# A change to a kernel

A Trainium2 kernel in Tile. Each change is traced through the code before it is run; then its result is given, and at the end why.

## The inputs

From the reference program:

~~~python
D_MODEL = 1024
BATCH = 1
SEQ = 1024
DEPTH = 1
HEAD_DIM = 64
CONV_HEADS = 4
ATTN_HEADS = 8
SGU_HEADS = 4
CONV_W = CONV_HEADS * HEAD_DIM
ATTN_W = ATTN_HEADS * HEAD_DIM
SGU_W = SGU_HEADS * HEAD_DIM
D_MIX = CONV_W + ATTN_W + SGU_W
D_IN_PROJ = 3 * CONV_W + 3 * ATTN_W + 2 * SGU_W
CONV_WIDTH = 3
Q_BLOCK = 128
CHUNK = 128
D_FF = 4 * D_MODEL
PLE_DIM = 256
EPS = 1e-6
kernel_name = "hybrid_conv_stickbreak_sgu_block"
_drawn_inputs = setup_inputs
def setup_inputs(seed: int = 0) -> dict:
    key = jax.random.key(seed)
    ks = jax.random.split(key, 17)
    def nrm(k, shape, scale):
        return jax.random.normal(k, shape, jnp.float32) * scale
    def gain(k, shape):
        return 1.0 + 0.05 * jax.random.normal(k, shape, jnp.float32)
    return {
        "x": nrm(ks[0], (BATCH, SEQ, D_MODEL), 1.0),
        "p": nrm(ks[1], (DEPTH, BATCH, SEQ, PLE_DIM), 1.0),
        "norm1_g": gain(ks[2], (DEPTH, D_MODEL)),
        "w_in": nrm(ks[3], (DEPTH, D_MODEL, D_IN_PROJ), D_MODEL ** -0.5),
        "conv_w": nrm(ks[4], (DEPTH, CONV_WIDTH, CONV_W), CONV_WIDTH ** -0.5),
        "q_norm_g": gain(ks[5], (DEPTH, HEAD_DIM)),
        "k_norm_g": gain(ks[6], (DEPTH, HEAD_DIM)),
        "sgu_norm_g": gain(ks[7], (DEPTH, SGU_W)),
        "sgu_w": nrm(ks[8], (DEPTH, SGU_HEADS, CHUNK, CHUNK), CHUNK ** -0.5),
        "sgu_b": gain(ks[9], (DEPTH, SGU_HEADS, CHUNK)),
        "w_out": nrm(ks[10], (DEPTH, D_MIX, D_MODEL), D_MIX ** -0.5),
        "norm2_g": gain(ks[11], (DEPTH, D_MODEL)),
        "w_ff1": nrm(ks[12], (DEPTH, D_MODEL, D_FF), D_MODEL ** -0.5),
        "w_ff2": nrm(ks[13], (DEPTH, D_FF, D_MODEL), D_FF ** -0.5),
        "norm3_g": gain(ks[14], (DEPTH, D_MODEL)),
        "w_ple_gate": nrm(ks[15], (DEPTH, D_MODEL, D_MODEL), D_MODEL ** -0.5),
        "w_ple_proj": nrm(ks[16], (DEPTH, PLE_DIM, D_MODEL), PLE_DIM ** -0.5),
    }
def setup_inputs(seed=0):
    import zlib
    import numpy as np
    out = dict(_drawn_inputs(seed))
    spreads = {}
    factors = {'q_norm_g': 5.839, 'k_norm_g': 5.822, 'sgu_norm_g': 5.89, 'sgu_b': 4.35, 'norm3_g': 35.417}
    for name, (base, spread) in spreads.items():
        noise = np.random.default_rng([zlib.crc32(name.encode()), seed]).standard_normal(out[name].shape)
        drawn = base * np.exp(spread * noise) if base else spread * noise
        out[name] = __import__('jax').numpy.asarray(drawn.astype(out[name].dtype))
    for name, factor in factors.items():
        out[name] = (out[name] * factor).astype(out[name].dtype)
    return out
~~~

## The kernel

This version passes the check below.

~~~python
from contextlib import ExitStack
import concourse.bass as bass
import concourse.tile as tile
from concourse import mybir
from concourse._compat import with_exitstack
F32 = mybir.dt.float32
F32R = mybir.dt.float32r
AF = mybir.ActivationFunctionType
ALU = mybir.AluOpType
AX = mybir.AxisListType
P = 128
T = 1024
D = 1024
KT = D // P
HT = 512
HD = 64
PLE = 256
FT = 16
EPS = 1e-6
STAGES = 7
WBUFS = 20
SLOTS = 56
LATE = {"w": 22, "raw": 4, "sum": 6, "tmp": 12, "R": 2}
KC = 8
WARM = 8
UNITS = [(0, 3), (3, 3), (6, 2)]
@with_exitstack
def hybrid_block(ctx: ExitStack, tc: tile.TileContext, a: dict):
    nc = tc.nc
    PSUM = bass.MemoryType.PSUM
    const = ctx.enter_context(tc.tile_pool(name="const", bufs=1))
    small = ctx.enter_context(tc.tile_pool(name="small", bufs=4))
    sp = ctx.enter_context(tc.tile_pool(name="sp", bufs=SLOTS))
    dram = ctx.enter_context(tc.tile_pool(name="dram", bufs=1, space=bass.MemoryType.DRAM))
    front = ExitStack()
    wp = front.enter_context(tc.tile_pool(name="wp", bufs=WBUFS))
    stp = front.enter_context(tc.tile_pool(name="stp", bufs=STAGES))
    tp = front.enter_context(tc.tile_pool(name="tp", bufs=6))
    ps_mm = front.enter_context(tc.tile_pool(name="ps_mm", bufs=2, space=PSUM))
    ps_z = front.enter_context(tc.tile_pool(name="ps_z", bufs=2, space=PSUM))
    ps_tr = front.enter_context(tc.tile_pool(name="ps_tr", bufs=3, space=PSUM))
    ps_av = front.enter_context(tc.tile_pool(name="ps_av", bufs=1, space=PSUM))
    n_of = [0]
    def name(s):
        n_of[0] += 1
        return f"{s}_{n_of[0]}"
    def slot(s, dt=F32, shape=(P, HT)):
        return sp.tile(list(shape), dt, tag="slot", name=name(s))
    def stage(src, cols=HT, queue=nc.sync):
        t = stp.tile([P, HT], F32, tag="stage", name=name("stage"))[:, :cols]
        queue.dma_start(t, src)
        return t
    def pair(s, shape=(P, HT)):
        return slot(s + "_hi", F32R, shape), slot(s + "_lo", F32R, shape)
    def halves(s, dt=F32, shape=(P, HT)):
        return [slot(s, dt, shape) for _ in range(2)]
    def tmp(s, dt=F32, shape=(P, HT)):
        return tp.tile(list(shape), dt, tag="tmp", name=name(s))
    def half_tmp(s, dt=F32):
        return tp.tile([P, 256], dt, tag="half", name=name(s), bufs=3)
    def bank(pool, s):
        return pool.tile([P, HT], F32, tag=pool.name, name=name(s))
    av_bank = bank(ps_av, "av")
    av_of, turn_of = [0], [0]
    def wide_bank(s):
        turn_of[0] ^= 1
        return bank((ps_mm, ps_z)[turn_of[0]], s)
    half = [slice(0, HT), slice(HT, T)]
    def block(t):
        return t // 4, slice(t % 4 * P, (t % 4 + 1) * P)
    ones = const.tile([P, P], F32, name="ones")
    nc.gpsimd.memset(ones, 1.0)
    warm = bank(ps_tr, "warm")
    for _ in range(WARM):
        nc.tensor.matmul(warm[:, :P], ones, ones, start=True, stop=True)
    ident = const.tile([P, P], F32, name="ident")
    nc.gpsimd.memset(ident, 0.0)
    nc.gpsimd.affine_select(out=ident, in_=ident, pattern=[[-1, P]], base=0,
                            channel_multiplier=1, compare_op=ALU.not_equal, fill=1.0)
    mhalf = const.tile([P, 8], F32, name="mhalf")
    nc.gpsimd.memset(mhalf, -0.5)
    def load_const(key, shape):
        t = const.tile(list(shape), F32, name=f"c_{key}")
        nc.gpsimd.dma_start(t, a[key])
        return t
    g1 = load_const("g1", [P, KT])
    g2 = load_const("g2", [P, KT])
    g3 = load_const("g3", [P, KT])
    gq = load_const("gq", [P, 1])
    gk = load_const("gk", [P, 1])
    def split(src, hi, lo, scale=None, low=nc.vector):
        if scale is None:
            nc.scalar.copy(hi, src)
            low.tensor_tensor(out=lo, in0=src, in1=hi, op=ALU.subtract)
        else:
            nc.scalar.activation(hi, src, AF.Copy, scale=scale)
            nc.vector.scalar_tensor_tensor(out=lo, in0=src, scalar=scale, in1=hi,
                                           op0=ALU.mult, op1=ALU.subtract)
    def load_w(src, cols, low=nc.vector):
        st = stage(src, cols)
        hi = wp.tile([P, 384], F32R, tag="w", name=name("whi"))
        lo = wp.tile([P, 384], F32R, tag="w", name=name("wlo"))
        split(st, hi[:, :cols], lo[:, :cols], low=low)
        return hi, lo
    def load_units(src):
        out = []
        for u0, n in UNITS:
            hi, lo = load_w(src[:, u0 * P:(u0 + n) * P], n * P)
            out += [(hi[:, i * P:(i + 1) * P], lo[:, i * P:(i + 1) * P]) for i in range(n)]
        return out
    def product(ps, terms, first=True, last=True):
        for i, ((lh, ll), (rh, rl)) in enumerate(terms):
            nc.tensor.matmul(ps, lh, rh, start=first and i == 0, stop=False)
            nc.tensor.matmul(ps, lh, rl, start=False, stop=False)
            nc.tensor.matmul(ps, ll, rh, start=False, stop=last and i == len(terms) - 1)
    def cols(parts, sl):
        return parts[0][:, sl], parts[1][:, sl]
    def power_mhalf(out, in_, n):
        nc.gpsimd.tensor_tensor(out=out, in0=in_, in1=mhalf[:, :n], op=ALU.pow)
    def square_sum(acc, src, first, eng=nc.gpsimd):
        if first:
            nc.scalar.activation(acc, src, AF.Square)
        else:
            sq = tmp("sq")
            nc.scalar.activation(sq, src, AF.Square)
            eng.tensor_tensor(out=acc, in0=acc, in1=sq, op=ALU.add)
    def mean_square(acc, s):
        ps = bank(ps_tr, "ms_ps")
        for t in range(4):
            nc.tensor.matmul(ps[:, 2 * t:2 * t + 2], acc[:, t * P:(t + 1) * P], ones[:, :2],
                             start=True, stop=True)
        ms = small.tile([P, 4], F32, tag=f"ms{s}", name=name("ms"), bufs=1)
        nc.vector.tensor_scalar(out=ms, in0=ps.rearrange("p (t two) -> p t two", two=2)[:, :4, 0],
                                scalar1=1.0 / D, scalar2=EPS, op0=ALU.mult, op1=ALU.add)
        r = small.tile([P, 4], F32, tag=f"r{s}", name=name("r"), bufs=1)
        power_mhalf(r, ms, 4)
        return ms, r
    def spread(r, R):
        diag = slot("diag", shape=(P, 4, P))
        nc.vector.tensor_tensor(
            out=diag, in0=ident.unsqueeze(1).broadcast_to([P, 4, P]),
            in1=r.unsqueeze(2).broadcast_to([P, 4, P]), op=ALU.mult)
        ps = bank(ps_tr, "R_ps")
        nc.tensor.matmul(ps, ones, diag.rearrange("p t c -> p (t c)"), start=True, stop=True)
        nc.scalar.copy(R, ps)
        return R
    def root_spread(acc, s, R):
        return spread(mean_square(acc, s)[1], R)
    S1 = halves("S1")
    xn = [[None, None] for _ in range(KT)]
    ms1e, r1, r1h = [], [], []
    def normalize(h):
        for k in range(KT):
            xt = stage(a["xT"][k * P:(k + 1) * P, half[h]])
            xn[k][h] = pair("xn")
            split(xt, *xn[k][h], scale=g1[:, k:k + 1])
            square_sum(S1[h], xt, k == 0, nc.vector)
            yield 1
    def root(h):
        ms, r = mean_square(S1[h], f"1{h}")
        r1h.append(r)
        nc.vector.tensor_scalar_mul(ms, ms, EPS)
        for t in range(4):
            ms1e.append(ms[:, t:t + 1])
            r1.append(r[:, t:t + 1])
    attn_scope = ExitStack()
    at = attn_scope.enter_context(tc.tile_pool(name="at", bufs=2))
    lo_p, hi_p = slice(0, HD), slice(HD, P)
    emitted, waiting = [0], []
    def later(units, piece):
        waiting.append((emitted[0] + units, piece))
    def stream(*gens):
        for g in gens:
            for units in g:
                emitted[0] += units
                yield units
                while waiting and waiting[0][0] <= emitted[0]:
                    units = waiting.pop(0)[1]()
                    emitted[0] += units
                    yield units
        while waiting:
            yield waiting.pop(0)[1]()
    def take(gen, units):
        while units > 0:
            got = next(gen, None)
            if got is None:
                return
            units -= got
            yield got
    def weave(first, first_total, second, second_total):
        done = [0, 0]
        while True:
            if done[0] * second_total <= done[1] * first_total:
                got = next(first, None)
                if got is None:
                    return
                done[0] += got
            else:
                done[1] += next(second, 1000)
    w_sums = dram.tile([4, 512, 2048], F32, name="w_sums")
    PIECES = 4
    PASSES = [((0, "A21"), (2, "A11")), ((1, "A11"), (3, "A12")), ((0, "+A22"), (2, "+A21")),
              ((1, "+S1"), (3, "+S2"))]
    LAG = {"A": 0, "+A": 1, "+S1": 2, "+S2": 3}
    def block_sums(i, behind):
        with tc.issue_after(behind.ins):
            for to, what in PASSES[i % 4]:
                piece = i // 4 - LAG[what if what[:2] == "+S" else what[:-2]]
                if not 0 <= piece < PIECES:
                    continue
                of, rows = what[-3:].strip("+"), slice(piece * P, (piece + 1) * P)
                if of[0] == "S":
                    src = w_sums[int(of[1]) - 1]
                else:
                    src = a["w_ff2"][2 * (int(of[1]) - 1) + int(of[2]) - 1]
                    src = src.rearrange("c j p n -> (c j p n)").rearrange("(r n) -> r n", n=2048)
                if what[0] == "+":
                    nc.gpsimd.dma_start(w_sums[to, rows], src[rows], accum_op=ALU.add,
                                        max_dma_last_dim=2048)
                else:
                    nc.gpsimd.dma_start(w_sums[to, rows], src[rows])
    last_pool = [None]
    heads = {}
    y_dram = dram.tile([6, 2, P, HT], F32, name="y_dram")
    def project(pr):
        wk = [load_w(a["w_qkv"][pr, k], 384, nc.gpsimd if pr and k % 2 == 0 else nc.vector)
              for k in range(KT)]
        QS = [[None, None], [None, None]]
        KH = [[None, None], [None, None]]
        KL = [None, None]
        V = [None] * 4
        low_q = [None, None]
        heads[pr] = QS, KH, KL, V, low_q
        for t in range(KT):
            th, ts = block(t)
            if t % 4 == 0:
                KL[th] = slot("KL", F32R)
                KH[0][th] = slot("KH", F32R)
                QS[0][th] = slot("QS", F32R)
                low_q[th] = slot("q_lo", F32R)
                QS[1][th] = slot("QS", F32R)
                KH[1][th] = slot("KH", F32R)
            ps = bank(ps_mm, "qkv_ps")[:, :384]
            for k0 in range(0, KT, 2):
                product(ps, [(cols(xn[k][th], ts), wk[k]) for k in (k0, k0 + 1)],
                        k0 == 0, k0 == KT - 2)
                yield 18
            sq = half_tmp("qk_sq")
            nc.scalar.activation(sq, ps[:, :256], AF.Square)
            ss = small.tile([P, 4], F32, tag="ss", name=name("ss"))
            nc.vector.tensor_reduce(out=ss, in_=sq.rearrange("p (h d) -> p h d", d=HD),
                                    axis=AX.X, op=ALU.add)
            nc.vector.tensor_scalar(out=ss, in0=ss, scalar1=1.0 / HD, scalar2=ms1e[t],
                                    op0=ALU.mult, op1=ALU.add)
            rs = small.tile([P, 4], F32, tag="rs", name=name("rs"))
            power_mhalf(rs, ss, 4)
            if t % 2 == 0:
                qk = tp.tile([P, 2, 256], F32, tag="qk", name=name("qk"), bufs=2)
            nc.vector.tensor_tensor(
                out=qk[:, t % 2].rearrange("p (h d) -> p h d", d=HD),
                in0=ps[:, :256].rearrange("p (h d) -> p h d", d=HD),
                in1=rs.unsqueeze(2).broadcast_to([P, 4, HD]), op=ALU.mult)
            if t % 2 == 0:
                V[t // 2] = slot("V", F32R, (P, 2, 2, 2, HD))
            v = V[t // 2][:, t % 2]
            split(ps[:, 256:].rearrange("p (h d) -> p h d", d=HD), v[:, :, 0], v[:, :, 1], scale=r1[t])
            if t % 2 == 1:
                later(72, lambda t=t, qk=qk: turn_qk(heads[pr], t, qk))
    def turn_qk(head, t, qk):
        QS, KH, KL, _, low_q = head
        th = t // 4
        tr = bank(ps_tr, "qk_tr")
        for i in range(2):
            for j in range(2):
                o = j * 256 + i * P
                nc.tensor.transpose(tr[:, o:o + P], qk[:, i, j * P:(j + 1) * P], ident)
        ws = slice((t % 4 - 1) * P, (t % 4 + 1) * P)
        split(tr[:, :256], QS[0][th][:, ws], low_q[th][:, ws], scale=gq)
        split(tr[:, 256:], KH[0][th][:, ws], KL[th][:, ws], scale=gk)
        if t % 4 == 3:
            nc.scalar.copy(KH[1][th][hi_p], KH[0][th][hi_p])
            nc.scalar.copy(KH[1][th][lo_p], KH[0][th][hi_p])
            nc.scalar.copy(KH[0][th][hi_p], KH[0][th][lo_p])
            nc.vector.tensor_copy(QS[1][th][hi_p], QS[0][th][hi_p])
            nc.vector.tensor_copy(QS[1][th][lo_p], low_q[th][hi_p])
            nc.vector.tensor_copy(QS[0][th][hi_p], low_q[th][lo_p])
        return 8
    PROJECT = KT * 72 + 32
    def attend(pr):
        QS, KH, KL, V, _ = heads[pr]
        yb = halves("y_b")
        weights = {}
        def stick(hh, g):
            own = slice(hh * HD, (hh + 1) * HD)
            weights[hh, g] = []
            for t in (2 * g, 2 * g + 1):
                W = (t + 1) * P
                th, ts = block(t)
                diag = slice(t * P, W)
                rem = at.tile([P, T], F32, tag="rem", name=name("rem"), bufs=3)
                wt = at.tile([P, T], F32, tag="wt", name=name("wt"), bufs=4)
                for kh in reversed(range(th + 1)):
                    n = min(HT, W - kh * HT)
                    ks = slice(kh * HT, kh * HT + n)
                    z = bank(ps_z, "z")[:, :n]
                    nc.tensor.matmul(z, QS[hh][th][:, ts], KH[hh][kh][:, :n],
                                     start=True, stop=False)
                    nc.tensor.matmul(z, QS[hh][th][own, ts], KL[kh][own, :n],
                                     start=False, stop=True)
                    nc.scalar.activation(rem[:, ks], z, AF.Sigmoid, scale=-HD ** -0.5)
                    nc.scalar.activation(wt[:, ks], z, AF.Sigmoid, scale=HD ** -0.5)
                for buf, fill in ((rem, 1.0), (wt, 0.0)):
                    last_pool[0] = nc.gpsimd.affine_select(
                        out=buf[:, diag], in_=buf[:, diag], pattern=[[-1, P]], base=0,
                        channel_multiplier=1, compare_op=ALU.is_gt, fill=fill)
                back = rem[:, :W][:, ::-1]
                nc.vector.tensor_tensor_scan(out=back, data0=back, data1=back, initial=1.0,
                                             op0=ALU.mult, op1=ALU.bypass)
                (nc.vector if t in (3, 5, 7) else nc.gpsimd).tensor_tensor(
                    out=wt[:, :W - 1], in0=wt[:, :W - 1], in1=rem[:, 1:W], op=ALU.mult)
                weights[hh, g].append(wt)
                yield 2 * (t + 1) + 10
        def gather(hh, g):
            own = slice(hh * HD, (hh + 1) * HD)
            wts = weights.pop((hh, g))
            av_of[0] ^= 1
            av = av_bank[:, av_of[0] * 256:(av_of[0] + 1) * 256]
            def turn(j):
                tr = bank(ps_tr, "w_tr")
                n = 0
                parts = []
                for kb in (2 * j, 2 * j + 1):
                    first = 0 if kb <= 2 * g else 1
                    parts.append((kb, n, first))
                    for i in range(first, 2):
                        nc.tensor.transpose(tr[:, n:n + P], wts[i][:, kb * P:(kb + 1) * P], ident)
                        n += P
                hi, lo = tmp("wT_hi", F32R), tmp("wT_lo", F32R)
                split(tr[:, :n], hi[:, :n], lo[:, :n])
                return parts, hi, lo, n // P
            turned = []
            for j in range(-2, g + 1):
                if j + 2 <= g:
                    turned.append(turn(j + 2))
                    yield 2 * turned[-1][3] + 10
                if j < 0:
                    continue
                parts, hi, lo, _ = turned.pop(0)
                for kb, o, first in parts:
                    m = 256 - first * P
                    lhs = V[kb // 2][:, kb % 2, hh].rearrange("p two d -> p (two d)")
                    for part in (hi, lo):
                        nc.tensor.matmul(av[:, first * P:], lhs, part[:, o:o + m],
                                         start=kb == 0 and part is hi,
                                         stop=kb == 2 * g + 1 and part is lo)
                yield 8
            low = half_tmp("av_lo")
            nc.scalar.copy(low[:HD], av[HD:])
            nc.vector.tensor_tensor(out=yb[g // 2][own, (g % 2) * 256:(g % 2 + 1) * 256],
                                    in0=av[:HD], in1=low[:HD], op=ALU.add)
            if hh == 1 and g % 2 == 0:
                nc.sync.dma_start(y_dram[pr, g // 2], yb[g // 2])
        steps = [(0, g) for g in range(4)] + [(1, g) for g in reversed(range(4))]
        yield from stick(*steps[0])
        for i, step in enumerate(steps):
            if i + 1 < len(steps):
                yield from stick(*steps[i + 1])
            block_sums(8 * pr + i, last_pool[0])
            yield from gather(*step)
    ATTEND = 2 * (72 + 8 * 10 + 72 + 10 * 10 + 80)
    gs_b = const.tile([P, 256], F32, name="gs_b")
    nc.gpsimd.dma_start(gs_b, a["sgu_g"].partition_broadcast(P))
    sgb = load_const("sgu_b", [P, 4])
    cw = load_const("conv_w", [P, 2, 3])
    def gating():
        wsT = slot("wsT", shape=(P, 4, P))
        nc.sync.dma_start(wsT, a["sgu_wT"])
        nc.gpsimd.affine_select(out=wsT, in_=wsT, pattern=[[0, 4], [1, P]], base=0,
                                channel_multiplier=-1, compare_op=ALU.is_ge, fill=0.0)
        ws = pair("ws", (P, 4, P))
        split(wsT, *ws)
        wk = vu_parts
        def mix(th, vp, vu):
            turned = [slot("y_c") for _ in range(2)]
            for j in range(2):
                ps = bank(ps_tr, "sv").rearrange("p (g n) -> p g n", g=2)
                yc = tmp("yc", shape=(P, 4, 2, HD))
                for i in range(2):
                    g = 2 * j + i
                    product(ps[:, i], [((ws[0][:, g], ws[1][:, g]), (vp[0][:, g], vp[1][:, g]))])
                    for c in range(2):
                        nc.vector.scalar_tensor_tensor(
                            out=yc[:, 2 * c:2 * c + 2, i],
                            in0=ps[:, i, c * P:(c + 1) * P].rearrange("p (t e) -> p t e", e=HD),
                            scalar=sgb[:, g:g + 1], in1=vu[c][:, :, 256 + g * HD:256 + (g + 1) * HD],
                            op0=ALU.add, op1=ALU.mult)
                later(30 + 20 * j, lambda j=j, yc=yc: turn_c(th, j, yc, turned[j]))
            return 24
        def turn_c(th, j, yc, y):
            tr = bank(ps_tr, "c_tr")
            for t in range(4):
                nc.tensor.transpose(tr[:, t * P:(t + 1) * P],
                                    yc[:, t].rearrange("p g e -> p (g e)"), ident)
            nc.scalar.copy(y, tr)
            nc.sync.dma_start(y_dram[4 + j, th], y)
            return 8
        for t in range(KT):
            th, ts = block(t)
            ps = wide_bank("vu_ps")
            for k in range(KT):
                product(ps, [(cols(xn[k][th], ts), wk[k])], k == 0, k == KT - 1)
                yield 12
            if t % 4 == 0:
                root(th)
                yield 1
            if t % 4 == 0:
                vp = [at.tile([P, 4, 4 * HD], F32R, tag="rem", name=name("vn"), bufs=3)
                      for _ in range(2)]
                vus = []
            if t % 2 == 0:
                vus.append(at.tile([P, 2, HT], F32, tag="wt", name=name("vu"), bufs=4))
            vu = vus[-1][:, t % 2]
            nc.scalar.activation(vu, ps, AF.Gelu, scale=r1[t])
            v = vu[:, :256]
            v4 = v.rearrange("p (g e) -> p g e", e=HD)
            sq = half_tmp("v_sq")
            nc.scalar.activation(sq, v, AF.Square)
            ss = small.tile([P, 4], F32, tag="vss", name=name("vss"))
            nc.vector.tensor_reduce(out=ss, in_=sq.rearrange("p (g e) -> p g e", e=HD),
                                    axis=AX.X, op=ALU.add)
            nc.vector.tensor_scalar(out=ss, in0=ss, scalar1=1.0 / HD, scalar2=EPS,
                                    op0=ALU.mult, op1=ALU.add)
            rs = small.tile([P, 4], F32, tag="vrs", name=name("vrs"))
            power_mhalf(rs, ss, 4)
            nc.vector.tensor_tensor(out=v4, in0=v4, in1=rs.unsqueeze(2).broadcast_to([P, 4, HD]),
                                    op=ALU.mult)
            nc.vector.tensor_tensor(out=v, in0=v, in1=gs_b, op=ALU.mult)
            here = slice(t % 4 * HD, (t % 4 + 1) * HD)
            split(v4, vp[0][:, :, here], vp[1][:, :, here])
            if t % 4 == 3:
                later(250, lambda th=th, vp=vp, vu=vus: mix(th, vp, vu))
    y_a = []
    def convolve():
        R1 = [spread(r, slot("R1")) for r in r1h]
        yield 32
        for i in range(2):
            u = halves("cv_u")
            acc = halves("cv_acc")
            y_a.append(acc)
            for which in ("c", "h", "b"):
                wu = load_units(a["w_conv"]["chb".index(which) * 2 + i])
                for h in range(2):
                    ps = bank(ps_mm, "cv_ps")
                    for k in range(KT):
                        product(ps, [(wu[k], xn[k][h])], k == 0, k == KT - 1)
                        yield 12
                    if which == "c":
                        nc.vector.tensor_tensor(out=u[h], in0=ps, in1=R1[h], op=ALU.mult)
                    elif which == "h":
                        nc.vector.tensor_tensor(out=u[h], in0=ps, in1=u[h], op=ALU.mult)
                        nc.gpsimd.tensor_tensor(out=u[h], in0=u[h], in1=R1[h], op=ALU.mult)
                        nc.scalar.activation(acc[h], u[h], AF.Copy, scale=cw[:, i, 2:3])
                        for back in (1, 2):
                            w = cw[:, i, 2 - back:3 - back]
                            spans = [(u[h][:, :HT - back], acc[h][:, back:])]
                            if h:
                                spans.append((u[0][:, HT - back:], acc[1][:, :back]))
                            for src, dst in spans:
                                nc.vector.scalar_tensor_tensor(out=dst, in0=src, scalar=w, in1=dst,
                                                               op0=ALU.mult, op1=ALU.add)
                        nc.gpsimd.tensor_tensor(out=acc[h], in0=acc[h], in1=R1[h], op=ALU.mult)
                    else:
                        nc.vector.tensor_tensor(out=acc[h], in0=ps, in1=acc[h], op=ALU.mult)
    CONVOLVE = 6 * 2 * KT * 12
    pp_dram = dram.tile([KT, P, T], F32, name="pp_dram")
    p_parts = [[None, None], [None, None]]
    wple = []
    for h in range(2):
        for k in range(2):
            st = stage(a["pT"][k * P:(k + 1) * P, half[h]])
            if h == 0:
                wple.append([load_w(a["w_ple_proj"][k * P:(k + 1) * P, :384], 384)])
            p_parts[k][h] = pair("p")
            split(st, *p_parts[k][h])
    for c0, n in UNITS[1:]:
        for k in range(2):
            wple[k].append(load_w(a["w_ple_proj"][k * P:(k + 1) * P, c0 * P:(c0 + n) * P], n * P))
    vu_parts = []
    first_half = normalize(0)
    for n in range(KT):
        next(first_half)
        st = stage(a["w_vu"][n])
        vu_parts.append(pair("vu"))
        split(st, *vu_parts[n])
        pp = at.tile([P, T], F32, tag="wt", name=name("pp"), bufs=4)
        for h in range(2):
            ps = wide_bank("pp_ps")
            product(ps, [(cols(wple[k][n // 3], slice(n % 3 * P, (n % 3 + 1) * P)), p_parts[k][h])
                         for k in range(2)])
            (nc.vector.tensor_copy if h else nc.scalar.copy)(pp[:, half[h]], ps)
        nc.gpsimd.dma_start(pp_dram[n], pp)
    for _ in normalize(1):
        pass
    alone = stream(gating(), project(0))
    fill = stream(project(1), project(2), project(3), convolve())
    for _ in alone:
        pass
    for pr in range(4):
        while waiting:
            emitted[0] += waiting.pop(0)[1]()
        weave(attend(pr), ATTEND, fill, PROJECT if pr < 3 else CONVOLVE * 0.72)
    y = [[], []]
    def bring(h):
        i = len(y[h])
        src = stage(y_dram[i, h]) if i < 6 else y_a[i - 6][h]
        y[h].append(pair("y"))
        split(src, *y[h][-1])
    def early_units(src):
        out = []
        for i in range(2):
            st = stage(src[:, i * HT:(i + 1) * HT])
            parts = pair("wo")
            split(st, *parts)
            out += [cols(parts, slice(k * P, (k + 1) * P)) for k in range(4)]
        return out
    first_wu = {}
    for i in range(7):
        bring(0)
        if i in (2, 4):
            first_wu[2 * i - 4] = early_units(a["w_out"][2 * i - 4])
        for _ in take(fill, CONVOLVE * 0.28 / 7):
            pass
    for _ in fill:
        pass
    bring(0)
    y_parts = y
    attn_scope.close()
    front.close()
    late = ctx.enter_context(tc.tile_pool(name="late", bufs=1, reuse_waits="tile"))
    ps = ctx.enter_context(tc.tile_pool(name="ps", bufs=8, space=PSUM, reuse_waits="tile"))
    def late_slot(tag, s, dt=F32):
        return late.tile([P, HT], dt, tag=tag, name=name(s), bufs=LATE[tag])
    def late_bank(s):
        return ps.tile([P, HT], F32, tag="ps", name=name(s))
    def fetch(src, tag="raw"):
        t = late_slot(tag, "raw")
        nc.sync.dma_start(t, src)
        return t
    def two_parts(src, make):
        hi, lo = make("hi"), make("lo")
        split(src, hi, lo)
        return hi, lo
    def w_pair(src):
        return two_parts(fetch(src), lambda s: late_slot("w", f"w_{s}", F32R))
    def unit(parts, k):
        return cols(parts, slice(k * P, (k + 1) * P))
    def plain_units(src):
        parts = [w_pair(src[:, i * HT:(i + 1) * HT]) for i in range(2)]
        return [unit(parts[k // 4], k % 4) for k in range(KT)]
    OPERAND = {1: "A11", 2: "A12", 4: "A22", 5: "S1", 6: "S2", 7: "S3", 3: "S4"}
    def w_block(key, of, *at):
        return a[key][(2 * (int(of[1]) - 1) + int(of[2]) - 1, *at)]
    def down_operand(p, c, j):
        of = OPERAND[p]
        if of[0] == "A":
            return w_block("w_ff2", of, c, j)
        s = w_sums[int(of[1]) - 1].rearrange("r n -> (r n)")
        return s.rearrange("(c j p n) -> c j p n", j=4, p=P, n=2 * HT)[c, j]
    def subtract(eng, out, x, y):
        return eng.tensor_tensor(out=out, in0=x, in1=y, op=ALU.subtract)
    def add(eng, out, x, y):
        return eng.tensor_tensor(out=out, in0=x, in1=y, op=ALU.add)
    def token_sums(b11, b12, b21, b22, eng, t1, t2, t3, t4):
        subtract(eng, t1, b11, b12)
        add(eng, t2, b22, t1)
        subtract(eng, t3, b22, b12)
        subtract(eng, t4, t2, b21)
    def run(bank, w, b, first, last):
        for k, ((lh, ll), (rh, rl)) in enumerate(zip(w, b, strict=True)):
            for i, (l, r) in enumerate(((lh, rh), (lh, rl), (ll, rh))):
                nc.tensor.matmul(bank, l, r, start=first and k == 0 and i == 0,
                                 stop=k == len(b) - 1 and i == 2, skip_group_check=True)
    UP = (1, 6, 5, 7, 2, 3, 4)
    FIRST = (1, 2, 6, 5, 7, 3, 4)
    raw_of, up_pairs = {}, {}
    def load_up(q, to, of):
        tag = "sum" if to[0] == "S" else "raw"
        raw_of[q, to] = fetch(w_block("w_ff1", of, q), tag)
    def add_up(q, to, of):
        src = raw_of[q, of] if of[0] == "S" else w_block("w_ff1", of, q)
        nc.gpsimd.dma_start(raw_of[q, to], src, accum_op=ALU.add)
    def pair_up(q, p):
        parts = two_parts(raw_of[q, OPERAND[p]], lambda s: late_slot("w", f"w_{s}", F32R))
        up_pairs[q, p] = [unit(parts, k) for k in range(4)]
    events = []
    for q in range(FT):
        base = 7 * (q - 1)
        events += [(base + at, what, q, *args) for at, what, *args in (
            (-6, load_up, "S1", "A21"), (-4, add_up, "S1", "A22"),
            (-4.1, load_up, "S2", "A11"), (-2, add_up, "S2", "S1"),
            (-1.1, load_up, "S3", "A11"), (1, add_up, "S3", "A21"),
            (0.1, load_up, "S4", "A12"), (2.1, add_up, "S4", "S2"),
            (-2.1, load_up, "A11", "A11"),
            (-1.2 if q == 0 else 2, load_up, "A12", "A12"), (4, load_up, "A22", "A22"))]
        for k, p in enumerate(UP if q else FIRST):
            events.append((base + k + (0.5 if q else 2.5), pair_up, q, p))
    events.sort(key=lambda e: e[0])
    def supply(until):
        while events and events[0][0] < until:
            _, what, *args = events.pop(0)
            what(*args)
    S2 = [late_slot("R", "S2") for _ in range(2)]
    h_dram = dram.tile([KT, 2, P, HT], F32, name="h_dram")
    hg = [[None, None] for _ in range(KT)]
    hn = {p: [None] * 4 for p in range(1, 8)}
    R2 = S2
    def late_squares(acc, src, first, by_dma=False):
        if first:
            nc.scalar.activation(acc, src, AF.Square)
            return
        sq = late_slot("tmp", "sq")
        nc.scalar.activation(sq, src, AF.Square)
        if by_dma:
            nc.gpsimd.dma_start(acc, sq, accum_op=ALU.add)
        else:
            add(nc.gpsimd, acc, acc, sq)
    def root_of(acc, s):
        ps_ms = late_bank("ms_ps")
        for t in range(4):
            nc.tensor.matmul(ps_ms[:, 2 * t:2 * t + 2], acc[:, t * P:(t + 1) * P], ones[:, :2],
                             start=True, stop=True)
        ms = small.tile([P, 4], F32, tag=f"ms{s}", name=name("ms"), bufs=1)
        nc.vector.tensor_scalar(out=ms, in0=ps_ms.rearrange("p (t two) -> p t two", two=2)[:, :4, 0],
                                scalar1=1.0 / D, scalar2=EPS, op0=ALU.mult, op1=ALU.add)
        r = small.tile([P, 4], F32, tag=f"r{s}", name=name("r"), bufs=1)
        power_mhalf(r, ms, 4)
        diag = late_slot("tmp", "diag").rearrange("p (t c) -> p t c", c=P)
        nc.vector.tensor_tensor(
            out=diag, in0=ident.unsqueeze(1).broadcast_to([P, 4, P]),
            in1=r.unsqueeze(2).broadcast_to([P, 4, P]), op=ALU.mult)
        return diag
    def spread_root(diag, R):
        bank_r = late_bank("R_ps")
        nc.tensor.matmul(bank_r, ones, diag.rearrange("p t c -> p (t c)"), start=True, stop=True)
        nc.scalar.copy(R, bank_r)
    def hn_pair(src):
        return two_parts(src, lambda s: slot(f"hn_{s}", F32R))
    for h in range(2):
        for n in (0, 4, 1, 5, 2, 6, 3, 7):
            if h == 1:
                if n == 4:
                    diag = root_of(S2[0], "20")
                elif n == 5:
                    spread_root(diag, R2[0])
                supply({6: -11, 3: -8, 7: -4.4}.get(n, -100))
            wu = first_wu[n] if h == 0 and n in first_wu else plain_units(a["w_out"][n])
            xt = fetch(a["xT"][n * P:(n + 1) * P, half[h]], "sum")
            o_ps = late_bank("o_ps")
            product(o_ps, [(wu[k], y_parts[h][k]) for k in range(KT)])
            if h == 0:
                i = len(y_parts[1])
                src = fetch(y_dram[i, 1], "sum") if i < 6 else y_a[i - 6][1]
                y_parts[1].append(two_parts(src, lambda s: late_slot("w", f"y_{s}", F32R)))
            t = hg[n][h] = late_slot("tmp", "h")
            evicted = add(nc.vector, t, o_ps, xt)
            nc.gpsimd.dma_start(h_dram[n, h], t)
            late_squares(S2[h], t, n == 0, True)
            nc.scalar.activation(t, t, AF.Copy, scale=g2[:, n:n + 1])
            j = n % 4
            if h == 0:
                hn[1 if n < 4 else 2][j] = hn_pair(t)
            elif n >= 4:
                b11, b12, b21 = hg[j][0], hg[j][1], hg[n][0]
                t2 = late_slot("tmp", "t2")
                token_sums(b11, b12, b21, t, nc.vector, b11, t2, b12, b21)
                for p, src in ((6, t2), (5, b11), (7, b12), (3, t), (4, b21)):
                    hn[p][j] = hn_pair(src)
    f_dram = dram.tile([FT, 7, P, HT], F32, name="f_dram")
    def squared(t, src, h, bound):
        nc.vector.scalar_tensor_tensor(out=t, in0=src, scalar=0.0, in1=R2[h], op0=bound, op1=ALU.mult)
        nc.scalar.activation(t, t, AF.Square)
    stores = []
    with tc.issue_after(evicted.ins):
        supply(0)
    for i in range(FT):
        slots = iter(range(7 * i, 7 * i + 7))
        def product_up(bank, p, first, last):
            slot_no = next(slots)
            run(bank, up_pairs.pop((i, p)), hn[p], first, last)
            supply(slot_no + 1)
            if stores:
                to, t = stores.pop(0)
                nc.sync.dma_start(to, t)
        ba, bb, bc, bd = (late_bank("f_ps") for _ in range(4))
        product_up(ba, 1, True, False)
        v = late_slot("tmp", "v")
        nc.scalar.copy(v, ba)
        if i == 0:
            product_up(ba, 2, False, True)
            diag = root_of(S2[1], "21")
        product_up(bb, 6, True, True)
        if i == 0:
            spread_root(diag, R2[1])
        subtract(nc.vector, v, v, bb)
        product_up(bd, 5, True, False)
        f22 = late_slot("tmp", "f")
        add(nc.vector, f22, bd, v)
        product_up(bc, 7, True, False)
        add(nc.vector, f22, bc, f22)
        squared(f22, f22, 1, ALU.min)
        if i:
            product_up(ba, 2, False, True)
        f11 = late_slot("tmp", "f")
        squared(f11, ba, 0, ALU.max)
        product_up(bd, 3, False, True)
        f12 = late_slot("tmp", "f")
        add(nc.vector, f12, bd, v)
        squared(f12, f12, 1, ALU.max)
        product_up(bc, 4, False, True)
        f21 = v
        add(nc.vector, f21, bc, v)
        squared(f21, f21, 0, ALU.min)
        t1, t2, t4 = (late_slot("tmp", s) for s in ("t1", "t2", "t4"))
        t3 = f12
        token_sums(f11, f12, f21, f22, nc.gpsimd, t1, t2, t3, t4)
        stores += [(f_dram[i, p - 1], t) for p, t in
                   ((3, f22), (1, f11), (2, f21), (5, t1), (6, t2), (7, t3), (4, t4))]
    for to, t in stores:
        nc.sync.dma_start(to, t)
    h_res = [[None, None] for _ in range(KT)]
    u_sum = [None] * 4
    h3 = [[None, None] for _ in range(KT)]
    S3 = [late_slot("R", "S3") for _ in range(2)]
    R3 = S3
    DOWN = (1, 5, 2, 3, 6, 7, 4)
    CHUNKS = FT // KC
    steps = [(c, p, j) for c in range(CHUNKS) for p in DOWN for j in range(4)]
    def f_pairs():
        for c in range(CHUNKS):
            for p in DOWN:
                for k in range(KC):
                    t = fetch(f_dram[c * KC + k, p - 1], "sum")
                    yield (c, p), two_parts(t, lambda s: slot(f"f_{s}", F32R))
    f_of, f_made = {}, f_pairs()
    def make_f(n):
        for _ in range(n):
            made = next(f_made, None)
            if made:
                f_of.setdefault(made[0], []).append(made[1])
    def down_parts():
        for c, p, j in steps:
            src = down_operand(p, c, j)
            parts = [w_pair(src[:, i * HT:(i + 1) * HT]) for i in range(KC // 4)]
            yield [unit(parts[k // 4], k % 4) for k in range(KC)]
    w_of, w_made = [], down_parts()
    make_f(KC)
    w_of.append(next(w_made))
    d_bank = {}
    MATE = {2: 1, 3: 5, 4: 7}
    def residual(n, h):
        if h_res[n][h] is None:
            h_res[n][h] = slot("h")
            nc.sync.dma_start(h_res[n][h], h_dram[n, h])
        return h_res[n][h]
    def finish(n, h):
        late_squares(S3[h], h_res[n][h], not seen[h])
        seen[h] = True
    seen = [False, False]
    for s, (c, p, j) in enumerate(steps):
        bank = d_bank.pop((MATE[p], j)) if p in MATE else late_bank("d_ps")
        if p in (1, 5, 7):
            d_bank[p, j] = bank
        w_of.append(next(w_made, None))
        make_f(KC // 4)
        run(bank, w_of.pop(0), f_of[c, p], p not in MATE, p not in (1, 5, 7))
        last = c == CHUNKS - 1
        if p == 1:
            if c == 0:
                u_sum[j] = slot("u")
                nc.scalar.copy(u_sum[j], bank)
            else:
                add(nc.vector, u_sum[j], u_sum[j], bank)
        elif p == 6:
            subtract(nc.vector, u_sum[j], u_sum[j], bank)
            if last:
                add(nc.vector, h_res[j][1], h_res[j][1], u_sum[j])
                finish(j, 1)
                for h in range(2):
                    t = residual(j + 4, h)
                    subtract(nc.vector, t, t, u_sum[j])
        elif p in (2, 3):
            t = residual(j, p - 2)
            add(nc.vector, t, t, bank)
            if last and p == 2:
                finish(j, 0)
        else:
            h = 0 if p == 4 else 1
            t = residual(j + 4, h)
            subtract(nc.vector, t, t, bank)
            if last and p != 5:
                finish(j + 4, h)
    for n, h in [(j + 4 * i, h) for i, h in ((0, 0), (0, 1), (1, 1), (1, 0)) for j in range(4)]:
        h3[n][h] = pair("h3")
        split(h_res[n][h], *h3[n][h], scale=g3[:, n:n + 1])
    diag = root_of(S3[1], "31")
    def gated(n, h, g_ps, c):
        gt = late_slot("tmp", "gt")[:, c]
        nc.vector.tensor_tensor(out=gt, in0=g_ps, in1=R3[h][:, c], op=ALU.mult)
        nc.scalar.activation(gt, gt, AF.Sigmoid)
        nc.vector.tensor_tensor(out=gt, in0=gt, in1=pps[n, h][:, c], op=ALU.mult)
        ot = late_slot("tmp", "ot")[:, c]
        nc.vector.tensor_tensor(out=ot, in0=gt, in1=h_res[n][h][:, c], op=ALU.add)
        queue = nc.sync if n >= KT - 2 else nc.gpsimd
        queue.dma_start(a["out"][n * P:(n + 1) * P, half[h]][:, c], ot)
    pps, undone = {}, []
    for n0 in range(0, KT, 2):
        wus = [plain_units(a["w_ple_gate"][n]) for n in (n0, n0 + 1)]
        for n, h in [(n, h) for h in (1, 0) for n in (n0, n0 + 1)]:
            pps[n, h] = fetch(pp_dram[n][:, half[h]], "sum")
            last = n == KT - 1 and h == 0
            for c in (slice(0, 256), slice(256, HT)) if last else (slice(0, HT),):
                g_ps = late_bank("g_ps")[:, c]
                product(g_ps, [(wus[n - n0][k], cols(h3[k][h], c)) for k in range(KT)])
                undone.append((n, h, g_ps, c))
                if n == 0:
                    if h == 0:
                        diag = root_of(S3[0], "30")
                    continue
                if n == 1:
                    spread_root(diag, R3[h])
                while undone:
                    gated(*undone.pop(0))
def kernel(**inputs):
    import numpy as np
    import concourse.bacc as bacc
    from concourse.bass_utils import run_bass_kernel_spmd
    i = {k: np.asarray(v) for k, v in inputs.items()}
    w_in = i["w_in"][0]
    q0, k0, v0, u0, s0 = 768, 1280, 1792, 2304, 2560
    def per_k(w):
        return w.reshape(-1, P, w.shape[1])
    def blocks(w):
        n = w.shape[1] // P
        return w.reshape(KT, P, n, P).transpose(2, 1, 0, 3).reshape(n, P, KT * P)
    def quad_blocks(w, j, k):
        r = w.reshape(2, -1, k, P, 2, j, P).transpose(4, 0, 1, 5, 3, 2, 6)
        return r.reshape(4, -1, j, P, k * P)
    def column(g):
        return g.reshape(-1, P).T
    qkv = [np.concatenate([w_in[:, o + pr * P:o + (pr + 1) * P] for o in (q0, k0, v0)], axis=1)
           for pr in range(4)]
    arrays = {
        "xT": i["x"][0].T,
        "pT": i["p"][0, 0].T,
        "g1": column(i["norm1_g"][0]),
        "g2": column(i["norm2_g"][0]),
        "g3": column(i["norm3_g"][0]),
        "gq": np.concatenate([i["q_norm_g"][0]] * 2)[:, None],
        "gk": np.concatenate([i["k_norm_g"][0]] * 2)[:, None],
        "w_qkv": np.stack([per_k(w) for w in qkv]),
        "w_vu": per_k(np.concatenate([w_in[:, s0:], w_in[:, u0:s0]], axis=1)),
        "w_conv": np.concatenate([blocks(w_in[:, 256:512]), blocks(w_in[:, 512:768]),
                                  blocks(w_in[:, :256])]),
        "conv_w": i["conv_w"][0].reshape(3, 2, P).transpose(2, 1, 0),
        "sgu_g": i["sgu_norm_g"][0],
        "sgu_wT": i["sgu_w"][0].transpose(2, 0, 1),
        "sgu_b": i["sgu_b"][0].T,
        "w_out": blocks(np.concatenate([i["w_out"][0][256:], i["w_out"][0][:256]])),
        "w_ff1": quad_blocks(i["w_ff1"][0], FT, 4)[:, 0],
        "w_ff2": quad_blocks(i["w_ff2"][0], 4, KC),
        "w_ple_gate": blocks(i["w_ple_gate"][0]),
        "w_ple_proj": i["w_ple_proj"][0],
    }
    arrays = {k: np.ascontiguousarray(v) for k, v in arrays.items()}
    nc = bacc.Bacc("TRN2", target_bir_lowering=False, num_devices=1)
    a = {k: nc.dram_tensor(f"in_{k}", v.shape, F32, kind="ExternalInput").ap()
         for k, v in arrays.items()}
    a["out"] = nc.dram_tensor("out_T", (D, T), F32, kind="ExternalOutput").ap()
    with tile.TileContext(nc, schedule_with_timeline_sim=True) as tc:
        hybrid_block(tc, a)
    r = run_bass_kernel_spmd(nc, [{f"in_{k}": v for k, v in arrays.items()}], core_ids=[0])
    return np.ascontiguousarray(r.results[0]["out_T"].T)[None]
~~~

## The check

Each version is built for the chip and then run in the instruction-level simulator with its race detector on. The run must end, and the outputs must be finite and agree with the reference within bounds. A version can fail by a data race, a semaphore race, a deadlock, NaN or inf, wrong values, a read of memory that it has not written, or a refusal by the build. The simulator fills memory that was never written with NaN and refuses most reads of bytes that still belong to an earlier tile. Tile gives a tile its slot at its first write; tiles of one tag take their slots in the order in which the code first writes them, while other ready work may be reordered; a deadlock over slots is found when the kernel is built.

## Change 1, to the kernel above

~~~diff
--- before.py
+++ after.py
@@ -603,7 +603,9 @@
             (-2.1, load_up, "A11", "A11"),
             (-1.2 if q == 0 else 2, load_up, "A12", "A12"), (4, load_up, "A22", "A22"))]
         for k, p in enumerate(UP if q else FIRST):
-            events.append((base + k + (0.5 if q else 2.5), pair_up, q, p))
+            events.append((base + k + 0.5 if q else -0.9 + k / 10 if k else -3.5, pair_up, q, p))
+    events = [(max(at, -0.95) if args[0] == 1 or args[1] in ("A12", "A22") else at, what, *args)
+              for at, what, *args in events]
     events.sort(key=lambda e: e[0])
     def supply(until):
         while events and events[0][0] < until:
@@ -647,12 +649,13 @@
         return two_parts(src, lambda s: slot(f"hn_{s}", F32R))
     for h in range(2):
         for n in (0, 4, 1, 5, 2, 6, 3, 7):
+            end = h == 1 and n in (3, 7)
             if h == 1:
-                if n == 4:
+                if n == 1:
                     diag = root_of(S2[0], "20")
-                elif n == 5:
+                elif n == 2:
                     spread_root(diag, R2[0])
-                supply({6: -11, 3: -8, 7: -4.4}.get(n, -100))
+                supply({4: -12, 1: -10, 5: -8, 2: -6, 6: -4, 7: -3}.get(n, -100))
             wu = first_wu[n] if h == 0 and n in first_wu else plain_units(a["w_out"][n])
             xt = fetch(a["xT"][n * P:(n + 1) * P, half[h]], "sum")
             o_ps = late_bank("o_ps")
@@ -664,8 +667,14 @@
             t = hg[n][h] = late_slot("tmp", "h")
             evicted = add(nc.vector, t, o_ps, xt)
             nc.gpsimd.dma_start(h_dram[n, h], t)
-            late_squares(S2[h], t, n == 0, True)
-            nc.scalar.activation(t, t, AF.Copy, scale=g2[:, n:n + 1])
+            if end:
+                g = late_slot("tmp", "hg")
+                nc.scalar.activation(g, t, AF.Copy, scale=g2[:, n:n + 1])
+                late_squares(S2[h], t, False, True)
+                t = hg[n][h] = g
+            else:
+                late_squares(S2[h], t, n == 0, True)
+                nc.scalar.activation(t, t, AF.Copy, scale=g2[:, n:n + 1])
             j = n % 4
             if h == 0:
                 hn[1 if n < 4 else 2][j] = hn_pair(t)
@@ -680,6 +689,7 @@
         nc.vector.scalar_tensor_tensor(out=t, in0=src, scalar=0.0, in1=R2[h], op0=bound, op1=ALU.mult)
         nc.scalar.activation(t, t, AF.Square)
     stores = []
+    supply(-0.85)
     with tc.issue_after(evicted.ins):
         supply(0)
     for i in range(FT):
@@ -699,10 +709,10 @@
             product_up(ba, 2, False, True)
             diag = root_of(S2[1], "21")
         product_up(bb, 6, True, True)
+        subtract(nc.vector, v, v, bb)
+        product_up(bd, 5, True, False)
         if i == 0:
             spread_root(diag, R2[1])
-        subtract(nc.vector, v, v, bb)
-        product_up(bd, 5, True, False)
         f22 = late_slot("tmp", "f")
         add(nc.vector, f22, bd, v)
         product_up(bc, 7, True, False)
~~~

### Trace

1. Hunks in order.
 - Events: the q=0 `pair_up` times change, and a rebuild clamps q=1 events and "A12"/"A22" events to at least -0.95. Touches tags raw, sum, w.
 - h==1 loop: `root_of(S2[0], "20")` moves from n=4 to n=1, `spread_root` from n=5 to n=2, with new `supply` bounds. Touches tmp, ps, `S2[0]`.
 - n in (3, 7) at h=1: a new tmp tile `g` holds the scaled value instead of scaling `t` in place.
 - `supply(-0.85)` is inserted before the `issue_after` block.
 - i=0 of the up loop: `spread_root(diag, R2[1])` moves behind `product_up(bd, 5)`.

2. How do the new times parse? `base + k + 0.5 if q else -0.9 + k / 10 if k else -3.5` gives, for q≥1, base+k+0.5 as before. For q=0 it gives -3.5 for k=0 and -0.8, -0.7, -0.6, -0.5, -0.4, -0.3 for k=1..6, with p = 1; 2, 6, 5, 7, 3, 4.
 In the rebuild `args[0]` is q. `args[1]` is a name, or the integer p, which never equals "A12". For q≥2 the A12 and A22 times are positive and unchanged.

3. Sorted events, q=0 (base -7): load S1 -13; load S2 -11.1; add S1 -11; load A11 -9.1; add S2 -9; load S3 -8.1; load S4 -6.9; add S3 -6; add S4 -4.9; pair 1 -3.5.
 At -0.95, ties keep list order because the sort key is only the time: A12(0), A22(0), then q=1 load S1, add S1, load S2, add S2 (+S1), load S3, load A11. Next come pairs 2, 6, 5, 7, 3, 4 of q=0, then load S4(1) at 0.1.
 Does any event read a `raw_of` entry before it exists? Pair 2 needs A12(0), loaded at -0.95; pair 4 needs A22(0), likewise; pair 3 needs S4, complete at -4.9. Add S2(1) reads S1(1), loaded and added to just before it. No KeyError and no early value.

4. Emission points at h=1, order 0,4,1,5,2,6,3,7:
 - n=4 (-12): load S1.
 - n=1 (-10): load S2, add S1.
 - n=5 (-8): load A11, add S2, load S3.
 - n=2 (-6): load S4; add S3 at exactly -6 is not below the bound.
 - n=6 (-4): add S3, add S4.
 - n=7 (-3): pair 1.
 After the loop, `supply(-0.85)` emits the whole -0.95 group, and `supply(0)` emits the six other pairs. `up_pairs.pop((0, p))` therefore finds all seven. For i=1, pair k is at k+0.5 and is emitted by `supply(k+1)` during i=0, ahead of its product.

5. Tag sum, 6 slots. From n=2 on, S1..S4(0) hold four and two remain for `xt` of n=2, 6, 3, 7. Each `xt` is freed by its eviction add, which waits on no later sum tile.
 After the loop S1(1) and S2(1) take the two that `xt` leaves. S3(1) would be a seventh live tile. Does it deadlock? Its load, printed before pairs 6 and 5, must wait until a q=0 sum is released.
 Pair 6 needs S2(0), complete since n=6 (its other reader, add S4, is also emitted there), and two w slots behind pair 2. Pair 2 needs A12(0), a raw tile coded before S3(1). None of these needs S3(1) or a later sum tile; they are ready work that may pass the blocked load. S3(1) then gets the slot. No cycle, though the order of release and request is reversed in code.
 From there S4(1) at 0.1 and S1(2) at 1 find the remaining q=0 slots already released by pairs 5, 7 and 3.

6. Tag w, 22 slots. `y_parts[1]` holds 16, one `plain_units` holds 4. Pair 1 at n=7 takes 2: 16 + 4 (n=3) + 2 = 22. The n=7 weights then wait for product n=3, which does not depend on pair 1. After product n=7, y and the weights free 20, and six pairs take 12, total 14. During i=0 each product frees 2 before the q=1 pair adds 2, so about 16 at most.

7. Tag raw, 4 slots. A11(0) is held from n=5 to pair 1 at n=7, leaving three for two weight fetches at a time. Then A12(0), A22(0), A11(1) use three. A12(1) is at 2 and A22(1) at 4, behind pairs 2 and 4. It closes by count.

8. Can the `issue_after` block cycle? It ties vector instructions to `evicted`, the n=7 add. That add needs product n=7, its weights, y and `xt`, all coded earlier; pair 1 is outside the block. The q=1 loads and gpsimd adds now sit outside it too, and S2(1) waits only for an `xt` released by an eviction.

9. Tag tmp, 12 slots. At n=1 the live first-half tiles are 1, 2, 3, 5, 6, 7: six. n=4's five (t2, b11, b12, b21, t) are draining into `hn_pair`, whose slots do not wait for `diag`. So `diag`, then t and sq, obtain space. The slot pool's 56 hn tiles are made in the same order as before.
 At n=3 and n=7 the first-half tiles have shrunk to two, so `g` fits once earlier pairs drain.

10. Is `g` consistent? `activation(g, t, ...)` writes `g` from unscaled `t`. `late_squares` squares `t`, still unscaled. The `h_dram` store also reads unscaled `t`. `t = hg[n][h] = g` comes before `b12 = hg[j][1]` at n=7 (j=3) and before the `token_sums` argument `t`. So the hn operands are scaled. `first=False` is right, since n=0 initialised `S2[1]`.

11. Is `S2[0]` finished at n=1? All its accumulations are at h=0, earlier in code, and Tile tracks accesses to it. `diag` is not rebound between n=1 and n=2. `spread_root` overwrites `S2[0]` (same tile as `R2[0]`) after `root_of` read it, and the first `R2[0]` reader is `squared(f11, ...)`.

12. In i=0, `R2[1]` is now written after `product_up(bd, 5)`. Its first reader `squared(f22, f22, 1, ALU.min)` follows `product_up(bc, 7)`, still later. PSUM: ba, bb, bc, bd, ms_ps and R_ps make 6 of 8 banks. The Trainium skill says a `first_mm` clears bits only in its own bank and written quadrants, so the `start=True` of R_ps leaves the open groups in ba and bd alone. `v` is coded before `diag` in tmp, and neither waits for the other's slot.

13. Weighing: no wrong name, early read or value change appears, and orderings come from tracked tile accesses. The riskiest new access is the S3(1) load, seventh on six sum slots, closed by `pair_up` of S2(0), which depends on nothing behind it. If anything failed it would be a slot deadlock at build. The forecast is a pass.

Verdict before the run: it passes the check (chance of passing: 77 in 100).

### Result

The version passed the check. It also gave the right result on a Trainium2 chip.

## Why change 1 passed

A near version deadlocked:

~~~text
DeadlockException: Deadlock detected!
Tile raw_1345_5952 (needed by I-5953, InstDMACopy from kernel.py::547) is waiting for a slot of tag 'sum' of pool 'late' (bufs=6); all of that tag's slots are held by raw_1264_5672, raw_1290_5756, raw_1303_5810, raw_1326_5886, raw_1337_5935, raw_1338_5938.
Tile raw_1393_6132 (needed by I-6133, InstDMACopy from kernel.py::547) is waiting for a slot of tag 'raw' of pool 'late' (bufs=4); all of that tag's slots are held by raw_1301_5805, raw_1302_5808, raw_1371_6058, raw_1374_6064.
If the tiles on a line above must be live at the same time, raise bufs= for their tag or give some of them another tag.
[cut]
~~~

From that version to this one:

~~~diff
--- before.py
+++ after.py
@@ -604,5 +604,7 @@
             (-1.2 if q == 0 else 2, load_up, "A12", "A12"), (4, load_up, "A22", "A22"))]
         for k, p in enumerate(UP if q else FIRST):
-            events.append((base + k + 0.5 if q else -0.9 + k / 10, pair_up, q, p))
+            events.append((base + k + 0.5 if q else -0.9 + k / 10 if k else -3.5, pair_up, q, p))
+    events = [(max(at, -0.95) if args[0] == 1 or args[1] in ("A12", "A22") else at, what, *args)
+              for at, what, *args in events]
     events.sort(key=lambda e: e[0])
     def supply(until):
@@ -654,5 +656,5 @@
                 elif n == 2:
                     spread_root(diag, R2[0])
-                supply({4: -12, 1: -10, 5: -8, 2: -6, 6: -4}.get(n, -100))
+                supply({4: -12, 1: -10, 5: -8, 2: -6, 6: -4, 7: -3}.get(n, -100))
             wu = first_wu[n] if h == 0 and n in first_wu else plain_units(a["w_out"][n])
             xt = fetch(a["xT"][n * P:(n + 1) * P, half[h]], "sum")
@@ -667,5 +669,5 @@
             nc.gpsimd.dma_start(h_dram[n, h], t)
             if end:
-                g = late_slot("w", "hg")
+                g = late_slot("tmp", "hg")
                 nc.scalar.activation(g, t, AF.Copy, scale=g2[:, n:n + 1])
                 late_squares(S2[h], t, False, True)
~~~

The tightest place is tag 'sum' with 6 slots. From n=2 of the second half, S1 to S4 of q=0 hold four, since their `pair_up` calls come after the loop; only two are left for each `xt`.

In the near version nothing clamped q=1. Its `load_up` of "S1" (-6) and "S2" (-4.1) fell below the -4 of `supply` at n=6, just before that trip's `fetch(a["xT"]...)`. They took the last two slots. Counting names, raw_1337 and raw_1338 are those two, six names go to `plain_units`, and raw_1345 is the `xt` of n=6. The four older holders are then S1 to S4 of q=0, released only by pairs emitted later.

`max(at, -0.95) if args[0] == 1` prevents this: the q=1 loads of S1, S2, S3 and A11 are emitted by `supply(-0.85)`, after the last `xt`.

The second printed line, on tag 'raw', likely follows. raw_1301 and raw_1302 fit A11 and A12 of q=0; raw_1371 and raw_1374 fit the n=7 weights, which queued in tag "w" behind `hg`, itself waiting on a blocked eviction. The clamp on "A12", pair 1 moved to -3.5 (emitted at n=7, which releases A11) and `late_slot("tmp", "hg")` remove those holds. The rule is slot order: tiles of one tag are first written in code order. The message supplies the holders.

The trace in hindsight. Step 5 decided it: four sum slots held, "two remain for `xt`", with steps 3 and 4 placing the q=1 loads after the loop. Two details are false. Step 5 says S2(0) is "complete since n=6"; its add at -9 is emitted at n=5, as step 4 itself lists; of the two only add S4 comes at n=6. Step 12 speaks of "the open groups in ba and bd"; with i=0, `product_up(ba, 2, False, True)` closes ba before `root_of`, so only bd is open when R_ps starts. Neither changes the outcome. The pass settles the doubt over S3(1) as seventh sum tile, and the counts for tags w, raw and tmp, for this build.

To carry over. When loads are moved earlier in a scheduled event list, count for each tag which tiles are still unreleased at every emission point, and check that later tiles of that tag that the releases depend on still find a slot.
